# A change to a kernel

A Trainium2 kernel in raw Bass for eight cores. Each change is traced through the code before it is run; then its result is given, and at the end why.

## The inputs

From the reference program:

~~~python
D_MODEL = 1024
BATCH = 8
SEQ = 2048
DEPTH = 4
N_MIXERS = 3
N_A_LAYERS = (DEPTH + 2) // 3
N_B_LAYERS = (DEPTH + 1) // 3
N_C_LAYERS = DEPTH // 3
A_CHUNK = 128
A_GROUPS = 8
A_WIDTH = 3 * D_MODEL
A_GROUP_DIM = A_WIDTH // A_GROUPS
B_WIDTH = D_MODEL
B_WINDOWS = (2, 4, 8, 16)
B_GROUPS = len(B_WINDOWS)
B_GROUP_DIM = B_WIDTH // B_GROUPS
C_WIDTH = D_MODEL
C_KERNEL = 31
MLP_HIDDEN = 4 * D_MODEL
EPS = 1e-6
kernel_name = "interleaved_gmlp_pool_conformer_trunk"
def setup_inputs(seed: int = 0) -> dict:
    key = jax.random.key(seed)
    ks = iter(jax.random.split(key, 32))
    def nrm(shape, scale):
        return jax.random.normal(next(ks), shape, jnp.float32) * scale
    def gain(shape, noise=0.05):
        return 1.0 + nrm(shape, noise)
    na, nb, nc = N_A_LAYERS, N_B_LAYERS, N_C_LAYERS
    return {
        "x": nrm((BATCH, SEQ, D_MODEL), 1.0),
        "norm_mix": gain((DEPTH, D_MODEL)),
        "norm_mlp": gain((DEPTH, D_MODEL)),
        "norm_final": gain((D_MODEL,)),
        "a_w_in": nrm((na, D_MODEL, 2 * A_WIDTH), D_MODEL ** -0.5),
        "a_b_in": nrm((na, 2 * A_WIDTH), 0.01),
        "a_vn_g": gain((na, A_WIDTH)),
        "a_vn_b": nrm((na, A_WIDTH), 0.01),
        "a_w_s": nrm((na, A_GROUPS, A_CHUNK, A_CHUNK), A_CHUNK ** -0.5),
        "a_b_s": gain((na, A_GROUPS, A_CHUNK), 0.1),
        "a_w_out": nrm((na, A_WIDTH, D_MODEL), A_WIDTH ** -0.5),
        "b_w_in": nrm((nb, D_MODEL, B_WIDTH), D_MODEL ** -0.5),
        "b_w_grp": nrm((nb, B_GROUPS, B_GROUP_DIM, B_GROUP_DIM), B_GROUP_DIM ** -0.5),
        "b_b_grp": nrm((nb, B_GROUPS, B_GROUP_DIM), 0.01),
        "b_scale": gain((nb, B_WIDTH), 0.1),
        "b_w_out": nrm((nb, B_WIDTH, D_MODEL), B_WIDTH ** -0.5),
        "c_w_in": nrm((nc, D_MODEL, 2 * C_WIDTH), D_MODEL ** -0.5),
        "c_w_dw": nrm((nc, C_KERNEL, C_WIDTH), C_KERNEL ** -0.5),
        "c_b_dw": nrm((nc, C_WIDTH), 0.01),
        "c_ln_g": gain((nc, C_WIDTH)),
        "c_ln_b": nrm((nc, C_WIDTH), 0.01),
        "c_w_out": nrm((nc, C_WIDTH, D_MODEL), C_WIDTH ** -0.5),
        "m_w1": nrm((DEPTH, D_MODEL, MLP_HIDDEN), D_MODEL ** -0.5),
        "m_w2": nrm((DEPTH, MLP_HIDDEN, D_MODEL), MLP_HIDDEN ** -0.5),
    }
~~~

## The kernel

This version passes the check below. Parts that the changes do not touch are left out, as marked.

~~~python
import numpy as np
from contextlib import ExitStack
import concourse.bass as bass
import concourse.mybir as mybir
from concourse.bass_utils import run_bass_kernel_spmd
F32 = mybir.dt.float32
BF16 = mybir.dt.bfloat16
AF = mybir.ActivationFunctionType
ALU = mybir.AluOpType
D = 1024
KC = 8
AW = 3072
ACJ = 24
HID = 4096
EPS = 1e-6
# ... lines 16 to 22 stand in the diff
    n = 0
    def add(name, ncols):
        nonlocal n
        cols[name] = n
        n += ncols
# ... lines 28 to 30 left out
    add("norm_final", 8)
    for ia in range(2):
        add(f"a_bu{ia}", ACJ)
        add(f"a_vng{ia}", ACJ)
# ... lines 35 to 41 stand in the diff
    return cols, n
PCOLS, NPCOL = _pvec_layout()
def _cols(v):
    v = np.asarray(v, dtype=np.float32).reshape(-1, 128)
    return np.ascontiguousarray(v.T)
def build_pvec(inp):
    pv = np.zeros((128, NPCOL), dtype=np.float32)
# ... lines 49 to 54 left out
    put("norm_final", inp["norm_final"])
    for ia in range(2):
        put(f"a_bu{ia}", inp["a_b_in"][ia][:AW])
        put(f"a_vng{ia}", inp["a_vn_g"][ia])
# ... lines 59 to 70 stand in the diff
        self.at = {}
        self.count = {}
        self.silent = True
    def start(self, silent):
        self.silent = silent
        self.count = {}
    def up(self, sem, *keys, by=1):
        n = self.count.get(sem, 0) + by
        self.count[sem] = n
        for key in keys:
            if self.silent and key in self.at:
                raise ValueError(f"marked twice: {key}")
            self.at[key] = (sem, n)
        return self.sems[sem], by
# ... lines 85 to 92 left out
    def wait_ge(self, key):
        if key is None or self.marks.silent:
            return
        sem, n = self.marks.at[key]
        if self.seen.get(sem, 0) < n:
            self.seen[sem] = n
            self.e.wait_ge(self.marks.sems[sem], n)
class Ring:
    def __init__(self, n):
        self.n = n
# ... lines 103 to 113 stand in the diff
NT = 4
S = 512 * NT
PHASES = ("a0", "m0", "b1", "m1", "c2", "m2", "a3", "m3")
def xv(l, fb=None):
    return 9 * l + (1 if fb is None else 2 + fb)
def build_program():
    nc = bass.Bass("TRN2", target_bir_lowering=False)
    es = ExitStack()
    dram = {}
    def din(name, shape):
        dram[name] = nc.dram_tensor(name, list(shape), F32, kind="ExternalInput").ap()
# ... lines 125 to 129 left out
    din("a_b_s", (2, 8 * 128))
    din("a_w_out", (2, AW, D))
    din("b_w_in", (1, D, D))
    din("b_w_grp", (1, 4, 256, 256))
# ... lines 134 to 139 stand in the diff
    def sb(name, shape, dt, stack=es):
        return stack.enter_context(nc.sbuf_tensor(name, list(shape), dt))
# ... lines 142 to 148 stand in the diff
    sems = {n: es.enter_context(nc.semaphore(n)) for n in sem_names}
    mark = Marks(sems)
    up = mark.up
    xT = sb("xT", (128, KC, S), F32)
    pv = sb("pv", (128, NPCOL), F32)
    ident = sb("ident", (128, 128), F32)
# ... lines 155 to 157 left out
    onesm = sb("onesm", (128, 128), BF16)
    epst = sb("epst", (128, 1), F32)
    ring = [sb(f"ring{i}", (128, SLOT_ELEMS), BF16) for i in range(NSLOT)]
    sqb = [sb(f"rsq{i}", (128, 512), BF16) for i in range(NSQ)]
    sdb = [sb(f"rsd{i}", (128, 512), F32) for i in range(2)]
# ... lines 163 to 169 stand in the diff
    with ExitStack() as ph:
        a_S = sb("a_S", (128, ACJ, 128), F32, ph)
        a_wmb = sb("a_wmb", (128, 8, 128), BF16, ph)
        a_brow = sb("a_brow", (128, AW), BF16, ph)
# ... lines 174 to 185 left out
    with ExitStack() as ph:
        b_pext = [sb(f"b_pext{i}", (128, KC, 528), F32, ph) for i in range(2)]
        b_tA = sb("b_tA", (128, KC, 528), F32, ph)
        b_tB = sb("b_tB", (128, 6, 528), F32, ph)
# ... lines 190 to 206 stand in the diff
    def slot(r, use):
        return r.of.get(use, 0) if mark.silent else r.of[use]
    def bank(use):
        return banks[slot(bank_ring, use)]
    def w_slot(use, a):
        s = ring[slot(w_ring, use)]
        return s[:].rearrange("p (a b) -> p a b", a=a)
    def before(l, mlp):
# ... lines 215 to 222 stand in the diff
    def pe_stat(pe, k):
        bk = pe_take(pe, ("stat", k))
        for kc in range(KC):
            pe.wait_ge(("sq", k, kc))
            keys = [("sq_taken", k, kc)] + ([("stat", k)] if kc == 7 else [])
            pe.e.matmul(bk[:], lhsT=onesm[:], rhs=sqb[slot(sq_ring, (k, kc))][:], start=(kc == 0), stop=(kc == 7)).then_inc(*up("stat_mm", *keys))
    def pe_mlp(pe, l):
        def w1(i):
            fb, tt = divmod(i, NT)
            if fb == 0:
                pe_stat(pe, ("m", l, tt))
            for fc in range(4):
                bk = pe_take(pe, ("w1", l, i, fc))
                pe.wait_ge(("w", "w1", l, fb))
# ... lines 237 to 243 stand in the diff
        def w2(i):
            fb, tt = divmod(i, NT)
            for dc in range(KC):
                bk = pe_take(pe, ("w2", l, i, dc))
# ... lines 248 to 250 left out
                for fc in range(4):
                    mm = pe.e.matmul(bk[:], lhsT=w[:, fc, dc * 128:(dc + 1) * 128], rhs=m_aT[i % 2][:, fc, :],
                                     start=(fc == 0), stop=(fc == 3))
                keys = [("w2", l, i, dc)] + ([("w_used", ("w2", l, fb))] if tt == 3 and dc == 7 else [])
                mm.then_inc(*up("banks", *keys))
# ... lines 256 to 259 left out
            if i > 28:
                pe_after(pe, l, i - 29)
            w2(i)
        pe_after(pe, l, 3)
# ... lines 264 to 273 stand in the diff
                if tt == 0 and vp == 2:
                    for half in range(2):
                        bk = pe_take(pe, ("tr", l, half))
                        pe.wait_ge(("consts",))
# ... lines 278 to 280 left out
                        tr.then_inc(*up("banks", ("tr", l, half)))
                if tt == 0 and vp == 4:
                    for half in range(2):
                        bk = pe_take(pe, ("rs", l, half))
                        pe.wait_ge(("wmf", l, 1))
                        pe.e.matmul(bk[:], lhsT=onesf[:], rhs=a_wmf[:, half * 4:half * 4 + 4, :], start=True, stop=True).then_inc(
                            *up("banks", ("rs", l, half)))
                for c in range(4):
                    bk = pe_take(pe, ("v", l, tt, vp, c))
# ... lines 290 to 296 left out
                    keys = [("v", l, tt, vp, c)] + ([("w_used", ("wv", l, tt, vp))] if c == 3 else [])
# ... lines 298 to 332 left out
        for tt in range(NT):
# ... lines 334 to 345 left out
    def pe_mixer_b(pe, l):
        def p_part(tt):
            for dc in range(KC):
# ... lines 349 to 352 left out
                for kc in range(KC):
                    mm = pe.e.matmul(bk[:], lhsT=w[:, kc, dc % 4 * 128:(dc % 4 + 1) * 128], rhs=hTp[tt % 2][:, kc, :], start=(kc == 0), stop=(kc == 7))
                keys = [("p", tt, dc)] + ([("w_used", ("bi", tt, dc // 4))] if dc % 4 == 3 else [])
                mm.then_inc(*up("banks", *keys))
        def o_part(tt):
            wg = w_slot(("bg", tt), 16)
            for g in range(4):
                for ec in range(2):
                    bk = pe_take(pe, ("g", tt, g, ec))
                    pe.wait_ge(("w", "bg", tt))
                    pe.wait_ge(("pooled", tt, g))
                    for kk in range(2):
                        mm = pe.e.matmul(bk[:], lhsT=wg[:, g * 2 + kk, ec * 128:(ec + 1) * 128], rhs=b_pooled[:, 2 * g + kk, :], start=(kk == 0), stop=(kk == 1))
                    keys = [("g", tt, g, ec)] + ([("w_used", ("bg", tt))] if (g, ec) == (3, 1) else [])
                    mm.then_inc(*up("banks", *keys))
            for dc in range(KC):
                bk = pe_take(pe, ("bo", tt, dc))
# ... lines 370 to 372 left out
                for kc in range(KC):
                    mm = pe.e.matmul(bk[:], lhsT=w[:, kc, dc % 4 * 128:(dc % 4 + 1) * 128], rhs=b_pooled[:, kc, :], start=(kc == 0), stop=(kc == 7))
                keys = [("bo", tt, dc)] + ([("w_used", ("bo", tt, dc // 4))] if dc % 4 == 3 else [])
                mm.then_inc(*up("banks", *keys))
        p_part(0)
        for tt in range(NT):
            if tt + 1 < NT:
                p_part(tt + 1)
# ... lines 381 to 435 stand in the diff
        for l in range(4):
            (pe_mixer_a, pe_mixer_b, pe_mixer_c)[l % 3](pe, l)
            pe_mlp(pe, l)
    def act_root(act, k, tt, v, dst, free):
        for kc in range(KC):
            i, old = sq_ring.take((k, kc))
            if old is not None:
                act.wait_ge(("sq_taken", *old))
            act.wait_ge(("x", kc, tt, v))
            act.e.activation(out=sqb[i][:], in_=xs(kc, tt), func=AF.Square).then_inc(*up("squares", ("sq", k, kc)))
        act.wait_ge(("stat", k))
        act.wait_ge(free)
        act.e.activation(out=dst, in_=bank(("stat", k))[:], func=AF.Sqrt, bias=epst[:, 0:1], scale=1.0).then_inc(
            *up("inv_root", ("root", k), ("drained", ("stat", k))))
    def act_norm(act, k, tt, v):
        i, old = sd_ring.take(k)
        act_root(act, k, tt, v, sdb[i][:], ("sd_used", old) if old is not None else None)
# ... lines 453 to 459 stand in the diff
            fb, tt = divmod(i, NT)
            if fb == 0:
                act_root(act, ("m", l, tt), tt, xv(l), m_rstd[:, tt, :], before(l, True))
            for fc in range(4):
                act.wait_ge(("rl", l, i, fc))
                act.wait_ge(("w2", l, i - 2, 7) if i > 1 else before(l, True))
                act.e.activation(out=m_aT[i % 2][:, fc, :], in_=m_rl[fc % 2][:], func=AF.Square).then_inc(*up("hidden", ("aT", l, i, fc)))
# ... lines 467 to 508 left out
        for tt in range(NT):
# ... lines 510 to 516 left out
    def act_mixer_b(act, l):
        bs = PCOLS["b_scale"]
        def p_part(tt):
            for dc in range(KC):
                act.wait_ge(("p", tt, dc))
                act.wait_ge(("halo", tt))
                act.wait_ge(before(l, False))
                act.e.activation(out=b_pext[tt % 2][:, dc, 16:528], in_=bank(("p", tt, dc))[:], func=AF.Copy).then_inc(
                    *up("p", ("pext", tt, dc), ("drained", ("p", tt, dc))))
        def o_part(tt):
            for g in range(4):
                for ec in range(2):
# ... lines 529 to 531 left out
                    act.e.activation(out=b_pooled[:, oc, :], in_=bank(("g", tt, g, ec))[:], func=AF.Identity, bias=b_bsp[:, oc:oc + 1],
                                     scale=pv[:, bs + oc:bs + oc + 1]).then_inc(*up("grp", ("y2", tt, oc), ("drained", ("g", tt, g, ec))))
        p_part(0)
        for tt in range(NT):
            if tt + 1 < NT:
                p_part(tt + 1)
            if tt + 2 < NT:
                act_norm(act, ("n", l, tt + 2), tt + 2, xv(l - 1, 7))
# ... lines 540 to 590 stand in the diff
        for l in range(4):
            (act_mixer_a, act_mixer_b, act_mixer_c)[l % 3](act, l)
            act_mlp(act, l)
    def dve_norm(dve, k, l, tt, v, dst, free):
        sd = sdb[slot(sd_ring, k)]
        g = PCOLS[f"norm_mix{l}"]
        dve.wait_ge(("root", k))
        dve.e.reciprocal(out=sd[:], in_=sd[:]).then_inc(*up("inv", ("inv", k)))
        dve.wait_ge(("inv", k))
        dve.wait_ge(("pv",))
        dve.wait_ge(free)
        for kc in range(KC):
            dve.wait_ge(("x", kc, tt, v))
            keys = [("h", l, tt, kc)] + ([("sd_used", k)] if kc == 7 else [])
            dve.e.scalar_tensor_tensor(out=dst[:, kc, :], in0=xs(kc, tt), scalar=pv[:, g + kc:g + kc + 1], in1=sd[:], op0=ALU.mult, op1=ALU.mult).then_inc(
                *up("h", *keys))
    def dve_add(dve, use, dc, tt, v):
        dve.wait_ge(use)
        dve.wait_ge(("x", dc, tt, v - 1))
        dve.e.tensor_tensor(out=xs(dc, tt), in0=bank(use)[:], in1=xs(dc, tt), op=ALU.add).then_inc(
# ... lines 611 to 618 stand in the diff
        g = PCOLS["norm_final"]
        dve.wait_ge(("root", k))
        dve.e.reciprocal(out=sd[:], in_=sd[:]).then_inc(*up("inv", ("inv", k)))
        dve.wait_ge(("inv", k))
        for kc in range(KC):
            dve.wait_ge(("x", kc, tt, xv(3, 7)))
            keys = [("y", kc, tt)] + ([("sd_used", k)] if kc == 7 else [])
            dve.e.scalar_tensor_tensor(out=xs(kc, tt), in0=xs(kc, tt), scalar=pv[:, g + kc:g + kc + 1], in1=sd[:], op0=ALU.mult, op1=ALU.mult).then_inc(
                *up("scaled", *keys))
    def dve_mlp(dve, l):
        g = PCOLS[f"norm_mlp{l}"]
        def w1(i):
            fb, tt = divmod(i, NT)
            if fb == 0:
# ... lines 633 to 639 stand in the diff
            for fc in range(4):
                dve.wait_ge(("w1", l, i, fc))
                dve.wait_ge(("inv", ("m", l, tt)))
                dve.wait_ge(("aT", l, i, fc - 2) if fc > 1 else ("aT", l, i - 1, fc + 2) if i else before(l, True))
                dve.e.scalar_tensor_tensor(out=m_rl[fc % 2][:], in0=bank(("w1", l, i, fc))[:], scalar=0.0, in1=m_rstd[:, tt, :], op0=ALU.max, op1=ALU.mult).then_inc(
                    *up("relu", ("rl", l, i, fc), ("drained", ("w1", l, i, fc))))
# ... lines 646 to 676 left out
                        dve.e.scalar_tensor_tensor(out=a_S[:, cj, :], in0=bank(("rs", l, g // 4))[:, g % 4 * 128:(g % 4 + 1) * 128],
                                                   scalar=pv[:, vb + cj:vb + cj + 1], in1=a_bsb[:, g, :], op0=ALU.mult, op1=ALU.add).then_inc(
                            *up("gain_bias", *keys))
# ... lines 680 to 702 left out
        v0 = 0 if l == 0 else xv(l - 1, 7)
# ... lines 704 to 709 left out
        for tt in range(NT):
# ... lines 711 to 719 left out
    def dve_mixer_b(dve, l):
        bg, bs = PCOLS["b_bgrp"], PCOLS["b_scale"]
        v0 = xv(l - 1, 7)
# ... lines 723 to 727 left out
                dve.e.tensor_copy(out=b_pext[tt % 2][:, :, 0:16], in_=b_pext[(tt - 1) % 2][:, :, 512:528]).then_inc(*up("halo", ("halo", tt)))
        def sums(tt):
# ... lines 730 to 741 left out
            for g, src in enumerate((b_tA[:, 0:2, :], b_tB[:, 0:2, :], b_tA[:, 4:6, :], b_tB[:, 4:6, :])):
                wn = B_WINDOWS[g]
                dve.e.scalar_tensor_tensor(out=b_pooled[:, 2 * g:2 * g + 2, :], in0=src[:, :, 16:W], scalar=1.0 / wn, in1=p[:, 2 * g:2 * g + 2, 16:W],
                                           op0=ALU.mult, op1=ALU.subtract).then_inc(*up("pooled", ("pooled" if tt else "pooled_", tt, g)))
                if tt == 0:
# ... lines 747 to 749 left out
                    dve.e.tensor_tensor(out=b_fx[:, :, 0:n], in0=src[:, :, 16:16 + n], in1=invc[:, 0:n].unsqueeze(1).broadcast_to([128, 2, n]), op=ALU.mult).then_inc(
# ... lines 751 to 753 left out
                    dve.e.tensor_tensor(out=b_pooled[:, 2 * g:2 * g + 2, 0:n], in0=b_fx[:, :, 0:n], in1=p[:, 2 * g:2 * g + 2, 16:16 + n], op=ALU.subtract).then_inc(
                        *up("pooled", ("pooled", 0, g), ("fixed", g)))
        dve.wait_ge(before(l, False))
        dve.e.tensor_tensor(out=b_bsp[:], in0=pv[:, bg:bg + 8], in1=pv[:, bs:bs + 8], op=ALU.mult).then_inc(*up("bsp", ("bsp",)))
        halo(0)
        for tt in range(NT):
            sums(tt)
            if tt + 1 < NT:
                halo(tt + 1)
            if tt + 2 < NT:
                dve_norm(dve, ("n", l, tt + 2), l, tt + 2, v0, hTp[tt % 2], ("p", tt, 7))
# ... lines 765 to 840 stand in the diff
            (dve_mixer_a, dve_mixer_b, dve_mixer_c)[l % 3](dve, l)
            dve_mlp(dve, l)
    def load(pool, use, src, shape):
        a, b = shape
        i, old = w_ring.take(use)
        if old is not None:
            pool.wait_ge(("w_used", old))
        if a * b == SLOT_ELEMS:
            dst = ring[i][:].rearrange("p (a b) -> p a b", a=a)
        else:
            dst = ring[i][:, 0:a * b].rearrange("p (a b) -> p a b", a=a)
        pool.e.dma_start(out=dst, in_=src, max_dma_last_dim=8192).then_inc(*up("w_in%d" % i, ("w", *use), by=16))
    def rows(w, lo, hi):
        return w[:, lo:hi].rearrange("(kc p) f -> p kc f", p=128)
# ... lines 855 to 873 left out
        for tt in range(NT):
# ... lines 875 to 881 left out
    def pool_mixer_b(pool, l):
# ... lines 883 to 886 left out
        for tt in range(NT):
            if tt + 1 < NT:
                p_part(tt + 1)
            load(pool, ("bg", tt), dram["b_w_grp"][0].rearrange("g (kk p) e -> p (g kk) e", p=128), (8, 256))
# ... lines 891 to 906 stand in the diff
        pool.e.memset(onesm[:], 1.0 / D).then_inc(*up("consts"))
        pool.e.memset(epst[:], EPS).then_inc(*up("consts"))
        pool.wait_ge(("onesf",))
        pool.e.affine_select(out=ident[:], in_=onesf[:], pattern=[[1, 128]], compare_op=ALU.is_equal, fill=0.0, base=0, channel_multiplier=-1).then_inc(
# ... lines 911 to 918 left out
    def sp_program(e):
        sp = Engine(e, mark)
        def load_x(tt, after):
            sp.wait_ge(after)
            for h in range(2):
                sp.e.dma_start(out=xT[:, h * 4:h * 4 + 4, tt * 512:(tt + 1) * 512],
                               in_=dram["x"][h * 512:(h + 1) * 512, tt * 512:(tt + 1) * 512].rearrange("(kc p) s -> p kc s", p=128)).then_inc(
# ... lines 926 to 939 left out
        for tt in range(NT):
# ... lines 941 to 944 left out
        for tt in range(NT):
# ... lines 946 to 964 left out
WEIGHTS = ("a_w_in", "a_b_in", "a_w_s", "a_w_out", "b_w_in", "b_w_grp", "b_w_out", "c_w_in", "c_w_out", "m_w1", "m_w2")
def kernel(**inputs):
    x = np.asarray(inputs["x"], dtype=np.float32)
# ... lines 968 to 973 stand in the diff
    return np.stack([np.ascontiguousarray(np.asarray(r["out"], dtype=np.float32).T) for r in res.results], axis=0)
~~~

## The check

Each version is built for the chip and then run in the instruction-level simulator with its race detector on. The run must end, and the outputs must be finite and agree with the reference within bounds. A version can fail by a data race, a semaphore race, a deadlock, NaN or inf, wrong values, a read of memory that it has not written, or a refusal by the build. The simulator fills memory that was never written with NaN and refuses most reads of bytes that still belong to an earlier tile.

## Change 1, to the kernel above

~~~diff
--- before.py
+++ after.py
@@ -16,7 +16,7 @@
 B_WINDOWS = (2, 4, 8, 16)
 CK = 31
 NSLOT = 5
-NSQ = 6
+NSQ = 5
 SLOT_ELEMS = 4096
 def _pvec_layout():
     cols = {}
@@ -35,7 +35,6 @@
         add(f"a_vnb{ia}", ACJ)
     add("b_bgrp", 8)
     add("b_scale", 8)
-    add("c_wdw", CK * 8)
     add("c_bdw", 8)
     add("c_lng", 8)
     add("c_lnb", 8)
@@ -59,12 +58,21 @@
         put(f"a_vnb{ia}", inp["a_vn_b"][ia])
     put("b_bgrp", np.asarray(inp["b_b_grp"][0]).reshape(-1))
     put("b_scale", inp["b_scale"][0])
-    wdw = np.asarray(inp["c_w_dw"][0], dtype=np.float32).reshape(CK, 8, 128)
-    pv[:, PCOLS["c_wdw"]:PCOLS["c_wdw"] + CK * 8] = wdw.transpose(2, 1, 0).reshape(128, 8 * CK)
     put("c_bdw", inp["c_b_dw"][0])
     put("c_lng", inp["c_ln_g"][0])
     put("c_lnb", inp["c_ln_b"][0])
     return pv
+def build_toep(w_dw):
+    w = np.asarray(w_dw, dtype=np.float32).reshape(CK, 8, 4, 32)
+    out = np.zeros((4, 32, 8, 2, 32, 32), dtype=np.float32)
+    for t in range(32):
+        for to in range(32):
+            k0, k1 = CK - 1 - to + t, t - to - 2
+            if 0 <= k0 < CK:
+                out[:, t, :, 0, :, to] = w[k0].transpose(1, 0, 2)
+            if 0 <= k1 < CK:
+                out[:, t, :, 1, :, to] = w[k1].transpose(1, 0, 2)
+    return np.ascontiguousarray(out.reshape(128, 8, 2 * 32 * 32))
 class Marks:
     def __init__(self, sems):
         self.sems = sems
@@ -103,11 +111,12 @@
         self.of = {}
         self.restart()
     def restart(self):
-        self.i = 0
+        self.order = list(range(self.n))
         self.held = [None] * self.n
-    def take(self, use):
-        slot = self.i % self.n
-        self.i += 1
+    def take(self, use, among=None):
+        slot = next(s for s in self.order if among is None or s in among)
+        self.order.remove(slot)
+        self.order.append(slot)
         old, self.held[slot] = self.held[slot], use
         self.of[use] = slot
         return slot, old
@@ -134,6 +143,7 @@
     din("b_w_out", (1, D, D))
     din("c_w_in", (1, D, 2 * D))
     din("c_w_out", (1, D, D))
+    din("toep", (128, 8, 2048))
     din("m_w1", (4, D, HID))
     din("m_w2", (4, HID, D))
     out_d = nc.dram_tensor("out", [D, S], F32, kind="ExternalOutput").ap()
@@ -142,7 +152,7 @@
     sem_names = ["x_in%d" % i for i in range(8)] + ["pv_in", "consts", "invc", "banks", "stat_mm", "squares", "inv_root",
                  "inv", "h", "mh", "relu", "hidden", "x_sum", "sel", "brow", "masked", "wmb", "gain_bias", "gelu_v", "v_stat",
                  "aggr", "v_root", "v_inv", "v_norm", "gelu_u", "gate", "gated", "bsp", "halo", "p", "sums", "pooled", "grp",
-                 "identb", "taps", "sig", "glu", "conv", "conv_sq", "mean", "var", "cinv", "cent", "z", "scaled"]
+                 "sig", "glu", "yT", "clear", "spread", "spread_p", "toep0", "toep1", "conv", "conv2", "acc", "mean", "var", "cinv", "cent", "z", "scaled"]
     sem_names += ["w_in%d" % i for i in range(NSLOT)]
     sem_names += ["%s%d" % (n, i) for i in range(2) for n in ("ws_in", "bs_in", "bv_in")]
     sem_names += ["out%d" % i for i in range(16)]
@@ -163,7 +173,7 @@
     hTp = [sb(f"hTp{i}", (128, KC, 512), BF16) for i in range(2)]
     banks = [es.enter_context(nc.psum_tensor(f"bank{i}", [128, 512], F32)) for i in range(8)]
     with ExitStack() as ph:
-        m_hT = sb("m_hT", (128, KC, S), BF16, ph)
+        h_all = hTp + [sb(f"m_hT{i}", (128, KC, 512), BF16, ph) for i in (2, 3)]
         m_aT = [sb(f"m_aT{i}", (128, 4, 512), BF16, ph) for i in range(2)]
         m_rl = [sb(f"m_rl{i}", (128, 512), F32, ph) for i in range(2)]
         m_rstd = sb("m_rstd", (128, NT, 512), F32, ph)
@@ -190,17 +200,17 @@
         b_pooled = sb("b_pooled", (128, KC, 512), BF16, ph)
         b_bsp = sb("b_bsp", (128, 8), F32, ph)
         b_fx = sb("b_fx", (128, 2, 16), F32, ph)
-    CW = 544
     with ExitStack() as ph:
-        c_identb = sb("c_identb", (128, 128), BF16, ph)
-        c_yext = sb("c_yext", (128, KC, CW), BF16, ph)
-        c_dg = [sb(f"c_dg{i}", (128, CK, 128), BF16, ph) for i in range(2)]
-        c_acc = [sb(f"c_acc{i}", (128, KC, 512), F32, ph) for i in range(2)]
-        c_msq = sb("c_msq", (128, 512), F32, ph)
+        c_reg = sb("c_reg", (128, 32768), BF16, ph)
+        c_y = sb("c_y", (128, 2, 512), BF16, ph)
         c_sg = [sb(f"c_sg{i}", (128, 512), F32, ph) for i in range(2)]
-        c_mean = sb("c_mean", (128, 512), F32, ph)
-        c_rstd = sb("c_rstd", (128, 512), F32, ph)
-        c_nr = [sb(f"c_nr{i}", (128, 512), F32, ph) for i in range(2)]
+        c_rs1 = sb("c_rs1", (128, 512), F32, ph)
+    c_yT = [c_reg[:, 16384 + dc * 2048:16384 + (dc + 1) * 2048].rearrange("p (b c) -> p b c", c=32) for dc in range(KC)]
+    c_acc = [c_reg[:, dc * 4096:(dc + 1) * 4096].bitcast(F32) for dc in range(KC)]
+    c_rs = [c_y[:].rearrange("p a b -> p (a b)").bitcast(F32), c_rs1[:]]
+    c_mean = [sdb[0], sdb[1]]
+    c_nr = c_sg
+    c_cT = [h[:].rearrange("p a b -> p (a b)").bitcast(F32) for h in hTp]
     bank_ring, w_ring, sq_ring, sd_ring = Ring(8), Ring(NSLOT), Ring(NSQ), Ring(2)
     def xs(kc, tt):
         return xT[:, kc, tt * 512:(tt + 1) * 512]
@@ -215,8 +225,8 @@
         if mlp:
             return ("x", 7, 3, xv(l))
         return ("x", 7, 3, xv(l - 1, 7)) if l else None
-    def pe_take(pe, use):
-        i, old = bank_ring.take(use)
+    def pe_take(pe, use, among=None):
+        i, old = bank_ring.take(use, among)
         if old is not None:
             pe.wait_ge(("drained", old))
         return banks[i]
@@ -237,7 +247,7 @@
                 pe.wait_ge(("mh", l, tt, 7))
                 w = w_slot(("w1", l, fb), 8)
                 for kc in range(KC):
-                    mm = pe.e.matmul(bk[:], lhsT=w[:, kc, fc * 128:(fc + 1) * 128], rhs=m_hT[:, kc, tt * 512:(tt + 1) * 512],
+                    mm = pe.e.matmul(bk[:], lhsT=w[:, kc, fc * 128:(fc + 1) * 128], rhs=h_all[tt][:, kc, :],
                                      start=(kc == 0), stop=(kc == 7))
                 keys = [("w1", l, i, fc)] + ([("w_used", ("w1", l, fb))] if tt == 3 and fc == 3 else [])
                 mm.then_inc(*up("banks", *keys))
@@ -264,10 +274,8 @@
     def pe_after(pe, l, tt):
         if l == 3:
             pe_stat(pe, ("f", 3, tt))
-        elif tt < ahead(l + 1):
+        elif tt < 2:
             pe_stat(pe, ("n", l + 1, tt))
-    def ahead(l):
-        return 1 if l == 2 else 2
     def pe_mixer_a(pe, l):
         def v_part(tt):
             for vp in range(6):
@@ -381,55 +389,76 @@
             if tt + 2 < NT:
                 pe_stat(pe, ("n", l, tt + 2))
             o_part(tt)
+    LOW, HIGH = (0, 1, 2, 3), (4, 5, 6, 7)
     def pe_mixer_c(pe, l):
-        def front_a(tt):
+        def glu(tt):
             for dc in range(KC):
                 for n in ("ca", "cg"):
                     bk = pe_take(pe, (n, tt, dc))
-                    pe.wait_ge(("w", n, tt, dc // 4))
+                    pe.wait_ge(("w", n, dc // 4))
                     pe.wait_ge(("h", l, tt, 7))
-                    w = w_slot((n, tt, dc // 4), 8)
+                    w = w_slot((n, dc // 4), 8)
                     for kc in range(KC):
-                        mm = pe.e.matmul(bk[:], lhsT=w[:, kc, dc % 4 * 128:(dc % 4 + 1) * 128], rhs=hTp[0][:, kc, :], start=(kc == 0), stop=(kc == 7))
-                    keys = [(n, tt, dc)] + ([("w_used", (n, tt, dc // 4))] if dc % 4 == 3 else [])
-                    mm.then_inc(*up("banks", *keys))
-        def front_b(tt):
-            for dc in range(KC):
-                bk = pe_take(pe, ("cv", tt, dc))
-                pe.wait_ge(("taps", tt, dc))
-                pe.wait_ge(("glu", tt, dc))
-                for k in range(CK):
-                    mm = pe.e.matmul(bk[:], lhsT=c_dg[dc % 2][:, k, :], rhs=c_yext[:, dc, 2 + k:514 + k], start=(k == 0), stop=(k == CK - 1))
-                mm.then_inc(*up("banks", ("cv", tt, dc)))
-            bm = pe_take(pe, ("cm", tt))
-            bq = pe_take(pe, ("cq", tt))
-            for dc in range(KC):
-                for bk, n in ((bm, "cm"), (bq, "cq")):
-                    pe.wait_ge(("sq", (n, tt), dc))
-                    keys = [("sq_taken", (n, tt), dc)] + ([(n, tt)] if dc == 7 else [])
-                    pe.e.matmul(bk[:], lhsT=onesm[:], rhs=sqb[slot(sq_ring, ((n, tt), dc))][:], start=(dc == 0), stop=(dc == 7)).then_inc(
-                        *up("stat_mm", *keys))
+                        mm = pe.e.matmul(bk[:], lhsT=w[:, kc, dc % 4 * 128:(dc % 4 + 1) * 128], rhs=hTp[tt % 2][:, kc, :], start=(kc == 0), stop=(kc == 7))
+                    mm.then_inc(*up("banks", (n, tt, dc)))
+        def conv(dc):
+            y = c_yT[dc]
+            pe.wait_ge(("spread", dc, 1))
+            pe.wait_ge(("spread", dc, 3))
+            pe.wait_ge(("yT", 3, dc))
+            for j in range(4):
+                bk = pe_take(pe, ("cv", dc, j), LOW)
+                for c in range(8):
+                    w0, w1 = (w_slot((n, dc % 2), 32)[:, j * 8 + c, :] for n in ("ca", "cg"))
+                    pe.e.matmul(bk[:, c * 64:(c + 1) * 64], lhsT=w0, rhs=y[:, :, j * 8 + c], start=True, stop=False)
+                    mm = pe.e.matmul(bk[:, c * 64 + 1:(c + 1) * 64], lhsT=w1, rhs=y[:, 0:63, j * 8 + c], start=False, stop=True)
+                keys = [("w_used", (n, dc % 2)) for n in ("ca", "cg")] if j == 3 and dc > 5 else []
+                mm.then_inc(*up("banks", ("cv", dc, j), *keys))
+        def stat(bm, bq, tt, dc):
+            for bk, n in ((bm, "cm"), (bq, "cq")):
+                pe.wait_ge(("sq", (n, tt), dc))
+                keys = [("sq_taken", (n, tt), dc)] + ([(n, tt)] if dc == 7 else [])
+                pe.e.matmul(bk[:], lhsT=onesm[:], rhs=sqb[slot(sq_ring, ((n, tt), dc))][:], start=(dc == 0), stop=(dc == 7)).then_inc(
+                    *up("stat_mm", *keys))
+        def back0():
+            bks = [pe_take(pe, ("co", 0, dc)) for dc in range(KC)]
+            for kc in range(KC):
+                pe.wait_ge(("z", 0, kc))
+                for dc in range(KC):
+                    pe.wait_ge(("w", "co", dc // 4))
+                    w = w_slot(("co", dc // 4), 8)
+                    mm = pe.e.matmul(bks[dc][:], lhsT=w[:, kc, dc % 4 * 128:(dc % 4 + 1) * 128], rhs=hTp[0][:, kc, :], start=(kc == 0), stop=(kc == 7))
+                    if kc == 7:
+                        mm.then_inc(*up("banks", ("co", 0, dc)))
         def back(tt):
-            z = hTp[0] if tt == 3 else hTp[1]
             for dc in range(KC):
                 bk = pe_take(pe, ("co", tt, dc))
-                pe.wait_ge(("w", "co", tt, dc // 4))
                 pe.wait_ge(("z", tt, 7))
-                w = w_slot(("co", tt, dc // 4), 8)
+                w = w_slot(("co", dc // 4), 8)
                 for kc in range(KC):
-                    mm = pe.e.matmul(bk[:], lhsT=w[:, kc, dc % 4 * 128:(dc % 4 + 1) * 128], rhs=z[:, kc, :], start=(kc == 0), stop=(kc == 7))
-                keys = [("co", tt, dc)] + ([("w_used", ("co", tt, dc // 4))] if dc % 4 == 3 else [])
+                    mm = pe.e.matmul(bk[:], lhsT=w[:, kc, dc % 4 * 128:(dc % 4 + 1) * 128], rhs=hTp[tt % 2][:, kc, :], start=(kc == 0), stop=(kc == 7))
+                keys = [("co", tt, dc)] + ([("w_used", ("co", dc // 4))] if tt == 3 and dc % 4 == 3 else [])
                 mm.then_inc(*up("banks", *keys))
-        front_a(0)
-        pe_stat(pe, ("n", l, 1))
-        front_b(0)
-        for tt in range(NT):
-            if tt + 1 < NT:
-                front_a(tt + 1)
-                if tt + 2 < NT:
-                    pe_stat(pe, ("n", l, tt + 2))
-                front_b(tt + 1)
-            back(tt)
+        glu(0)
+        pe_stat(pe, ("n", l, 2))
+        glu(1)
+        pe_stat(pe, ("n", l, 3))
+        glu(2)
+        glu(3)
+        held = [(pe_take(pe, ("cm", tt), HIGH), pe_take(pe, ("cq", tt), HIGH)) for tt in range(2)]
+        for dc in range(KC + 2):
+            if dc < KC:
+                conv(dc)
+            if dc > 1:
+                for tt in range(2):
+                    stat(*held[tt], tt, dc - 2)
+        back0()
+        for tt in (2, 3):
+            bm, bq = pe_take(pe, ("cm", tt)), pe_take(pe, ("cq", tt))
+            for dc in range(KC):
+                stat(bm, bq, tt, dc)
+            back(tt - 1)
+        back(3)
     def pe_program(e):
         pe = Engine(e, mark)
         pe.wait_ge(("consts",))
@@ -453,7 +482,7 @@
     def act_after(act, l, tt):
         if l == 3:
             act_norm(act, ("f", 3, tt), tt, xv(3, 7))
-        elif tt < ahead(l + 1):
+        elif tt < 2:
             act_norm(act, ("n", l + 1, tt), tt, xv(l, 7))
     def act_mlp(act, l):
         def w1(i):
@@ -540,51 +569,63 @@
             o_part(tt)
     def act_mixer_c(act, l):
         bd, lg, lb = PCOLS["c_bdw"], PCOLS["c_lng"], PCOLS["c_lnb"]
-        def front_a(tt):
+        def glu(tt):
             for dc in range(KC):
                 act.wait_ge(("cg", tt, dc))
                 act.wait_ge(("glu", tt, dc - 2) if dc > 1 else ("glu", tt - 1, dc + 6) if tt else before(l, False))
                 act.e.activation(out=c_sg[dc % 2][:], in_=bank(("cg", tt, dc))[:], func=AF.Sigmoid).then_inc(
                     *up("sig", ("sig", tt, dc), ("drained", ("cg", tt, dc))))
-        def front_b(tt, lt):
-            for dc in range(KC):
-                act.wait_ge(("cv", tt, dc))
-                act.wait_ge(("cent", tt - 2, dc) if tt > 1 else before(l, False))
-                act.e.activation(out=c_acc[tt % 2][:, dc, :], in_=bank(("cv", tt, dc))[:], func=AF.Identity, bias=pv[:, bd + dc:bd + dc + 1], scale=1.0).then_inc(
-                    *up("conv", ("conv", tt, dc), ("drained", ("cv", tt, dc))))
-                if lt is not None:
-                    if dc == 0:
-                        ln_root(lt)
-                    ln_chunk(lt, dc)
-            for dc in range(KC):
-                for n, func in (("cm", AF.Copy), ("cq", AF.Square)):
-                    i, old = sq_ring.take(((n, tt), dc))
-                    act.wait_ge(("sq_taken", *old))
-                    act.wait_ge(("conv", tt, dc))
-                    act.e.activation(out=sqb[i][:], in_=c_acc[tt % 2][:, dc, :], func=func).then_inc(*up("squares", ("sq", (n, tt), dc)))
+        def evict(dc):
+            for j in (0, 1):
+                act.wait_ge(("cv", dc, j))
+                act.wait_ge(("acc", dc - 2) if dc > 1 else ("cg", 2 + dc, 7))
+                act.e.activation(out=c_cT[dc % 2].rearrange("p (b c) -> p c b", c=32)[:, j * 8:(j + 1) * 8, :],
+                                 in_=bank(("cv", dc, j))[:].rearrange("p (c b) -> p c b", b=64), func=AF.Copy).then_inc(
+                    *up("conv", ("cT", dc, j), ("drained", ("cv", dc, j))))
+        def stat(tt, dc):
+            for n, func in (("cm", AF.Identity), ("cq", AF.Square)):
+                i, old = sq_ring.take(((n, tt), dc))
+                act.wait_ge(("sq_taken", *old))
+                act.wait_ge(("acc", dc))
+                act.e.activation(out=sqb[i][:], in_=c_acc[dc][:, tt * 512:(tt + 1) * 512], func=func, bias=pv[:, bd + dc:bd + dc + 1], scale=1.0).then_inc(
+                    *up("squares", ("sq", (n, tt), dc)))
+        def moments(tt):
             act.wait_ge(("cm", tt))
-            act.wait_ge(("cent", tt - 1, 7) if tt else before(l, False))
-            act.e.activation(out=c_mean[:], in_=bank(("cm", tt))[:], func=AF.Copy).then_inc(*up("mean", ("mean", tt), ("drained", ("cm", tt))))
+            act.wait_ge(("cent", tt - 2, 7) if tt > 1 else ("sd_used", ("n", l, 3)))
+            act.e.activation(out=c_mean[tt % 2][:], in_=bank(("cm", tt))[:], func=AF.Copy).then_inc(*up("mean", ("drained", ("cm", tt))))
+            act.wait_ge(("cq", tt))
+            act.wait_ge(("nr", tt - 2, 7) if tt > 1 else ("yT", 3, 7))
+            act.e.activation(out=c_rs[tt % 2], in_=bank(("cq", tt))[:], func=AF.Copy).then_inc(*up("mean", ("mean", tt), ("drained", ("cq", tt))))
         def ln_root(tt):
             act.wait_ge(("var", tt))
-            act.e.activation(out=c_rstd[:], in_=c_rstd[:], func=AF.Sqrt, bias=epst[:, 0:1], scale=1.0).then_inc(*up("inv_root", ("c_root", tt)))
+            act.e.activation(out=c_rs[tt % 2], in_=c_rs[tt % 2], func=AF.Sqrt, bias=epst[:, 0:1], scale=1.0).then_inc(*up("inv_root", ("c_root", tt)))
         def ln_chunk(tt, dc):
-            z = hTp[0] if tt == 3 else hTp[1]
             act.wait_ge(("nr", tt, dc))
-            act.wait_ge(("cg", 3, 7) if tt == 3 else ("co", tt - 1, 7) if tt else None)
-            act.e.activation(out=z[:, dc, :], in_=c_nr[dc % 2][:], func=AF.Silu, bias=pv[:, lb + dc:lb + dc + 1], scale=pv[:, lg + dc:lg + dc + 1]).then_inc(
+            act.wait_ge(("co", tt - 2, 7) if tt > 1 else ("acc", 7))
+            act.e.activation(out=hTp[tt % 2][:, dc, :], in_=c_nr[dc % 2][:], func=AF.Silu, bias=pv[:, lb + dc:lb + dc + 1], scale=pv[:, lg + dc:lg + dc + 1]).then_inc(
                 *up("z", ("z", tt, dc)))
-        front_a(0)
-        act_norm(act, ("n", l, 1), 1, xv(l - 1, 7))
-        front_b(0, None)
-        for tt in range(NT - 1):
-            front_a(tt + 1)
-            if tt + 2 < NT:
-                act_norm(act, ("n", l, tt + 2), tt + 2, xv(l - 1, 7))
-            front_b(tt + 1, tt)
-        ln_root(3)
-        for dc in range(KC):
-            ln_chunk(3, dc)
+        glu(0)
+        act_norm(act, ("n", l, 2), 2, xv(l - 1, 7))
+        glu(1)
+        act_norm(act, ("n", l, 3), 3, xv(l - 1, 7))
+        glu(2)
+        glu(3)
+        for dc in range(KC + 1):
+            if dc < KC:
+                evict(dc)
+            if dc > 0:
+                for tt in range(2):
+                    stat(tt, dc - 1)
+        moments(0)
+        moments(1)
+        for tt in range(NT):
+            ln_root(tt)
+            for dc in range(KC):
+                ln_chunk(tt, dc)
+                if tt in (1, 2):
+                    stat(tt + 1, dc)
+            if tt in (1, 2):
+                moments(tt + 1)
     def act_program(e):
         act = Engine(e, mark)
         act.wait_ge(("consts",))
@@ -611,8 +652,8 @@
             *up("x_sum", ("x", dc, tt, v), ("drained", use)))
     def dve_after(dve, l, tt):
         if l < 3:
-            if tt < ahead(l + 1):
-                dve_norm(dve, ("n", l + 1, tt), l + 1, tt, xv(l, 7), hTp[tt % 2], None)
+            if tt < 2:
+                dve_norm(dve, ("n", l + 1, tt), l + 1, tt, xv(l, 7), hTp[tt], ("w1", l, 28 + tt, 3))
             return
         k = ("f", 3, tt)
         sd = sdb[slot(sd_ring, k)]
@@ -633,7 +674,7 @@
                 dve.wait_ge(before(l, True))
                 for kc in range(KC):
                     dve.wait_ge(("x", kc, tt, xv(l)))
-                    dve.e.tensor_scalar(out=m_hT[:, kc, tt * 512:(tt + 1) * 512], in0=xs(kc, tt), scalar1=pv[:, g + kc:g + kc + 1], scalar2=None, op0=ALU.mult).then_inc(
+                    dve.e.tensor_scalar(out=h_all[tt][:, kc, :], in0=xs(kc, tt), scalar1=pv[:, g + kc:g + kc + 1], scalar2=None, op0=ALU.mult).then_inc(
                         *up("mh", ("mh", l, tt, kc)))
                 dve.wait_ge(("root", ("m", l, tt)))
                 dve.e.reciprocal(out=m_rstd[:, tt, :], in_=m_rstd[:, tt, :]).then_inc(*up("inv", ("inv", ("m", l, tt))))
@@ -765,76 +806,85 @@
             for dc in range(KC):
                 dve_add(dve, ("bo", tt, dc), dc, tt, xv(l))
     def dve_mixer_c(dve, l):
-        wd = PCOLS["c_wdw"]
+        bd = PCOLS["c_bdw"]
         v0 = xv(l - 1, 7)
-        def taps(tt, dc):
-            dve.wait_ge(("cv", tt, dc - 2) if dc > 1 else ("cv", tt - 1, dc + 6) if tt else before(l, False))
-            dve.wait_ge(("identb",))
-            col = wd + dc * CK
-            dve.e.tensor_tensor(out=c_dg[dc % 2][:], in0=c_identb[:].unsqueeze(1).broadcast_to([128, CK, 128]),
-                                in1=pv[:, col:col + CK].unsqueeze(2).broadcast_to([128, CK, 128]), op=ALU.mult).then_inc(*up("taps", ("taps", tt, dc)))
-        def front_a(tt):
-            if tt == 0:
-                dve.e.memset(c_yext[:, :, 0:32], 0.0).then_inc(*up("halo", ("c_halo", 0)))
-            else:
-                dve.wait_ge(("glu", tt - 1, 7))
-                dve.wait_ge(("cv", tt - 1, 7))
-                dve.e.tensor_copy(out=c_yext[:, :, 0:32], in_=c_yext[:, :, 512:544]).then_inc(*up("halo", ("c_halo", tt)))
-            dve.wait_ge(("c_halo", tt))
+        def glu(tt):
             for dc in range(KC):
                 dve.wait_ge(("ca", tt, dc))
                 dve.wait_ge(("sig", tt, dc))
-                dve.e.tensor_tensor(out=c_yext[:, dc, 32:CW], in0=bank(("ca", tt, dc))[:], in1=c_sg[dc % 2][:], op=ALU.mult).then_inc(
+                dve.wait_ge(("yT", tt, dc - 2) if dc > 1 else ("yT", tt - 1, dc + 6) if tt else None)
+                dve.e.tensor_tensor(out=c_y[:, dc % 2, :], in0=bank(("ca", tt, dc))[:], in1=c_sg[dc % 2][:], op=ALU.mult).then_inc(
                     *up("glu", ("glu", tt, dc), ("drained", ("ca", tt, dc))))
-        def front_b(tt, lt):
-            for dc in range(KC):
-                if dc + 2 < KC:
-                    taps(tt, dc + 2)
-                if lt is not None:
-                    if dc == 0:
-                        ln_head(lt)
-                    ln_chunk(lt, dc)
-            dve.wait_ge(("cq", tt))
-            dve.e.tensor_copy(out=c_rstd[:], in_=bank(("cq", tt))[:]).then_inc(*up("var", ("msq_in", tt), ("drained", ("cq", tt))))
+                dve.wait_ge(("glu", tt, dc))
+                dve.e.transpose(out=c_yT[dc][:, tt * 16:(tt + 1) * 16, :].rearrange("p b c -> p (b c)"), in_=c_y[:, dc % 2, :]).then_inc(*up("yT", ("yT", tt, dc)))
+        def clear(i):
+            dve.wait_ge(("cg", 3, 3 + 4 * i))
+            for n in ("ca", "cg"):
+                dve.e.memset(w_slot((n, i), 32).rearrange("p a b -> p (a b)").bitcast(F32), 0.0).then_inc(*up("clear", ("clear", n, i)))
+        def spread(dc, q):
+            lo, hi = 32 * q, 32 * q + 32
+            for part, n in enumerate(("ca", "cg")):
+                dve.wait_ge(("toep", dc))
+                dve.wait_ge(("clear", n, dc % 2))
+                dve.wait_ge(("cv", dc - 2, 3) if dc > 1 else None)
+                src = w_slot(("toep", dc), 4)[lo:hi, 2 * (dc % 2) + part, :].rearrange("p (c t) -> p c t", t=32)
+                keys = [("spread", dc, q)] if part else []
+                dve.e.tensor_copy(out=w_slot((n, dc % 2), 32)[lo:hi, :, lo:hi], in_=src).then_inc(*up("spread", *keys))
+        def evict(dc):
+            for j in (2, 3):
+                dve.wait_ge(("cv", dc, j))
+                dve.e.tensor_copy(out=c_cT[dc % 2].rearrange("p (b c) -> p c b", c=32)[:, j * 8:(j + 1) * 8, :],
+                                  in_=bank(("cv", dc, j))[:].rearrange("p (c b) -> p c b", b=64)).then_inc(
+                    *up("conv2", ("cT", dc, j), ("drained", ("cv", dc, j))))
+            dve.wait_ge(("cT", dc, 1))
+            dve.wait_ge(("cT", dc, 3))
+            dve.e.transpose(out=c_acc[dc], in_=c_cT[dc % 2]).then_inc(*up("acc", ("acc", dc)))
         def ln_head(tt):
+            rs, tmp = c_rs[tt % 2], c_nr[0]
             dve.wait_ge(("mean", tt))
-            dve.e.tensor_tensor(out=c_msq[:], in0=c_mean[:], in1=c_mean[:], op=ALU.mult).then_inc(*up("var", ("mm", tt)))
+            dve.wait_ge(("z", tt - 1, 6) if tt else None)
+            dve.e.tensor_tensor(out=tmp[:], in0=c_mean[tt % 2][:], in1=c_mean[tt % 2][:], op=ALU.mult).then_inc(*up("var", ("mm", tt)))
             dve.wait_ge(("mm", tt))
-            dve.e.tensor_tensor(out=c_rstd[:], in0=c_rstd[:], in1=c_msq[:], op=ALU.subtract).then_inc(*up("var", ("var", tt)))
+            dve.e.tensor_tensor(out=rs, in0=rs, in1=tmp[:], op=ALU.subtract).then_inc(*up("var", ("var", tt)))
             dve.wait_ge(("c_root", tt))
-            dve.e.reciprocal(out=c_rstd[:], in_=c_rstd[:]).then_inc(*up("cinv", ("cinv", tt)))
+            dve.e.reciprocal(out=rs, in_=rs).then_inc(*up("cinv", ("cinv", tt)))
         def ln_chunk(tt, dc):
             nr = c_nr[dc % 2]
-            dve.wait_ge(("conv", tt, dc))
+            dve.wait_ge(("acc", dc))
             dve.wait_ge(("mean", tt))
+            dve.wait_ge(("var", tt))
             dve.wait_ge(("z", tt, dc - 2) if dc > 1 else ("z", tt - 1, dc + 6) if tt else None)
-            dve.e.tensor_tensor(out=nr[:], in0=c_acc[tt % 2][:, dc, :], in1=c_mean[:], op=ALU.subtract).then_inc(*up("cent", ("cent", tt, dc)))
+            dve.e.scalar_tensor_tensor(out=nr[:], in0=c_acc[dc][:, tt * 512:(tt + 1) * 512], scalar=pv[:, bd + dc:bd + dc + 1], in1=c_mean[tt % 2][:],
+                                       op0=ALU.add, op1=ALU.subtract).then_inc(*up("cent", ("cent", tt, dc)))
             dve.wait_ge(("cent", tt, dc))
             dve.wait_ge(("cinv", tt))
-            dve.e.tensor_tensor(out=nr[:], in0=nr[:], in1=c_rstd[:], op=ALU.mult).then_inc(*up("cent", ("nr", tt, dc)))
+            dve.e.tensor_tensor(out=nr[:], in0=nr[:], in1=c_rs[tt % 2], op=ALU.mult).then_inc(*up("cent", ("nr", tt, dc)))
         def back(tt):
             for dc in range(KC):
                 dve_add(dve, ("co", tt, dc), dc, tt, xv(l))
         dve.wait_ge(before(l, False))
-        dve.e.tensor_copy(out=c_identb[:], in_=ident[:]).then_inc(*up("identb", ("identb",)))
-        taps(0, 0)
-        taps(0, 1)
-        front_a(0)
-        dve_norm(dve, ("n", l, 1), l, 1, v0, hTp[0], ("cg", 0, 7))
-        front_b(0, None)
-        for tt in range(NT):
-            if tt + 1 < NT:
-                taps(tt + 1, 0)
-                taps(tt + 1, 1)
-                front_a(tt + 1)
-                if tt + 2 < NT:
-                    dve_norm(dve, ("n", l, tt + 2), l, tt + 2, v0, hTp[0], ("cg", tt + 1, 7))
-                front_b(tt + 1, tt)
-                if tt + 2 == NT:
-                    ln_head(3)
-                    for dc in range(KC):
-                        ln_chunk(3, dc)
-            back(tt)
+        glu(0)
+        dve_norm(dve, ("n", l, 2), l, 2, v0, hTp[0], ("cg", 0, 7))
+        glu(1)
+        dve_norm(dve, ("n", l, 3), l, 3, v0, hTp[1], ("cg", 1, 7))
+        glu(2)
+        glu(3)
+        for i in range(2):
+            clear(i)
+            spread(i, 2)
+            spread(i, 3)
+        for dc in range(KC):
+            evict(dc)
+            if dc + 2 < KC:
+                spread(dc + 2, 2)
+                spread(dc + 2, 3)
+        for tt in range(NT):
+            ln_head(tt)
+            if tt:
+                back(tt - 1)
+            for dc in range(KC):
+                ln_chunk(tt, dc)
+        back(3)
     def dve_program(e):
         dve = Engine(e, mark)
         for l in range(4):
@@ -891,16 +941,38 @@
             for h in range(2):
                 load(pool, ("bo", tt, h), rows(dram["b_w_out"][0], h * 512, h * 512 + 512), (8, 512))
     def pool_mixer_c(pool, l):
-        def front_a(tt):
+        for h in range(2):
             for n, o in (("ca", 0), ("cg", D)):
-                for h in range(2):
-                    load(pool, (n, tt, h), rows(dram["c_w_in"][0], o + h * 512, o + h * 512 + 512), (8, 512))
-        front_a(0)
-        for tt in range(NT):
-            if tt + 1 < NT:
-                front_a(tt + 1)
-            for h in range(2):
-                load(pool, ("co", tt, h), rows(dram["c_w_out"][0], h * 512, h * 512 + 512), (8, 512))
+                load(pool, (n, h), rows(dram["c_w_in"][0], o + h * 512, o + h * 512 + 512), (8, 512))
+        i, old = w_ring.take(("toep", 0))
+        pool.wait_ge(("w_used", old))
+        for dc in range(KC):
+            w_ring.of[("toep", dc)] = i
+        def toep(dc):
+            pool.wait_ge(("spread", dc - 2, 1) if dc > 1 else None)
+            pool.wait_ge(("spread", dc - 2, 3) if dc > 1 else None)
+            pool.e.dma_start(out=ring[i][:, dc % 2 * 2048:(dc % 2 + 1) * 2048], in_=dram["toep"][:, dc, :], max_dma_last_dim=8192).then_inc(
+                *up("toep%d" % (dc % 2), ("toep", dc), by=16))
+        def spread(dc, q):
+            lo, hi = 32 * q, 32 * q + 32
+            for part, n in enumerate(("ca", "cg")):
+                pool.wait_ge(("toep", dc))
+                pool.wait_ge(("clear", n, dc % 2))
+                pool.wait_ge(("cv", dc - 2, 3) if dc > 1 else None)
+                src = w_slot(("toep", dc), 4)[lo:hi, 2 * (dc % 2) + part, :].rearrange("p (c t) -> p c t", t=32)
+                keys = ([("spread", dc, q)] + ([("w_used", ("toep", 0))] if dc == 7 else [])) if part else []
+                if q == 0:
+                    keys = keys[:1]
+                pool.e.tensor_copy(out=w_slot((n, dc % 2), 32)[lo:hi, :, lo:hi], in_=src).then_inc(*up("spread_p", *keys))
+        toep(0)
+        toep(1)
+        for dc in range(KC):
+            spread(dc, 0)
+            spread(dc, 1)
+            if dc + 2 < KC:
+                toep(dc + 2)
+        for h in range(2):
+            load(pool, ("co", h), rows(dram["c_w_out"][0], h * 512, h * 512 + 512), (8, 512))
     def pool_program(e):
         pool = Engine(e, mark)
         pool.e.memset(onesf[:], 1.0).then_inc(*up("consts", ("onesf",)))
@@ -968,6 +1040,7 @@
     shared = {n: np.ascontiguousarray(np.asarray(inputs[n], dtype=np.float32)) for n in WEIGHTS}
     shared["a_b_s"] = np.ascontiguousarray(np.asarray(inputs["a_b_s"], dtype=np.float32)).reshape(2, 8 * 128)
     shared["pvec"] = build_pvec(inputs)
+    shared["toep"] = build_toep(np.asarray(inputs["c_w_dw"])[0])
     nc = build_program()
     maps = [dict(shared, x=np.ascontiguousarray(x[i].T)) for i in range(N_CORES)]
     res = run_bass_kernel_spmd(nc, maps, core_ids=list(range(N_CORES)))
~~~

### Trace

1. Hunks, in order.
   - `NSQ` 6→5. Columns `c_wdw` leave `pv`. `build_toep` gives a (128, 8, 2048) input.
   - `Ring.take` becomes least-recently-used with an optional `among`. Semaphores: `identb`, `taps`, `conv_sq` go; `yT`, `clear`, `spread`, `spread_p`, `toep0/1`, `conv2`, `acc` come.
   - `m_hT` becomes `h_all` = `hTp` plus two buffers.
   - Mixer C buffers: `c_reg`, with `c_acc` over `c_yT`; `c_rs[0]` over `c_y`, `c_mean` over `sdb`, `c_nr` over `c_sg`, `c_cT` over `hTp`.
   - `pe_take` takes `among`; `ahead` becomes 2 everywhere.
   - Mixer C is rewritten on PE, ACT, DVE and Pool; `toep` joins the inputs.

2. Space. C before: 256+8704+15872+32768+2048+4096+2048+2048+4096 = 71936 B per partition. After: 65536+2048+4096+2048 = 73728, so +1792. The base loses 248·4 = 992 and one 1024 B square buffer, so −2016. The C peak falls by 224 B, and the MLP stack shrinks by 16 KiB.

3. Arithmetic of the convolution. Before, output s took `c_yext[2+k+s]` with data at 32, so tap k met y[s−30+k]. In one 32-block, k = 30−to+t, which is `k0`; from the previous block t−32 = to−30+k gives k = t−to−2, which is `k1`. `w[k0].transpose(1,0,2)` is (4,8,32), matching `out[:, t, :, 0, :, to]`. Partition is 32q+t; a slot viewed as (128, 32, 128) receives `[lo:hi, :, lo:hi]`, block diagonal, for each channel c. The DVE transpose works in 32×32 blocks, so `c_yT[dc]` holds [32q+t, b, c]. The output is bank[32q+to, c·64+b]; eviction scatters it to b·32+c; the fp32 transpose yields [32q+c, 32b+to], channel by time. Layout agrees.

4. PSUM bits. Eight channel groups share one bank, each with `start=True` on 64 columns and then `start=False` on columns 1..63. Does the next group's start spoil a previous one? The Trainium skill's PSUM page says a start clears bits over the bank, not data, and an add happens where the bit is set. Each pair is finished before the next starts, so the add lands on freshly set bits and finished columns keep their data. Column c·64 is written by no matmul with `stop=True`; that page says `last_mm` has no observable effect. Sound.

5. Banks. Four takes among `HIGH` move each bank to the end, so four distinct banks hold cm0, cq0, cm1, cq1; `conv` uses `LOW` only, bank j again for each dc, after `drained` of ("cv", dc−1, j). ACT evicts j 0,1 and DVE j 2,3, so no bank is read by both. `back0` takes all eight: the LOW ones drained by the evictions of dc 7, HIGH by `moments(0)` and `moments(1)`.

6. `c_acc` over `c_yT`. `c_acc[4]` covers `c_yT[0..1]`, and `c_acc[7]` covers `c_yT[6..7]`. Could a transpose overwrite y still needed? `evict(7)` waits ("cv",7,3), the last read of `c_yT[7]`; `evict(4)` is later than conv 1. Closed.

7. `c_cT` over `hTp`. ACT's first writes wait ("cg",2,7) and ("cg",3,7), the last reads of each half. DVE's `evict(dc)` waits only `cv(dc,j)`; has the transpose of dc−2 finished reading that buffer? DVE issues `spread(dc,3)` after that transpose; `conv(dc)` waits ("spread",dc,3); DVE then waits cv(dc,2). The skill calls the VectorE queue strict FIFO and has a held-off next op, so the increment comes after the transpose. ACT waits ("acc",dc−2) itself. ACT and DVE write interleaved but disjoint columns (c 0..15 and 16..31).

8. Weight slots. Loads take five slots: ca0, cg0, ca1, cg1, toep. `clear(i)` waits ("cg",3,3+4i), the last matmul on half i, and covers the whole slot, so off-diagonals are zero. Spreads wait toep, clear and ("cv",dc−2,3). `co` halves reuse ca0 and cg0 after ("cv",6,3), where `w_used` is marked once each (dc 6 for index 0, dc 7 for 1). The toep slot's `w_used` is marked only by Pool, while DVE reads partitions 64..127 too: can the MLP load overwrite those? The LRU order gives ca1 first, whose `w_used` is cv(7,3); that matmul waits ("spread",7,3) from DVE, and Pool passes that wait before reaching the toep slot. Closed.

9. toep semaphores. Even dc use `toep0`, odd `toep1`. `toep(dc+2)` waits both ("spread",dc,1) and ("spread",dc,3), whose engines already waited toep(dc), so no two DMAs on one semaphore overlap. Pool increments `spread_p`, DVE `spread`; likewise `conv` and `conv2`: one engine each. "Marked twice" does not occur: q==0 drops the second key.

10. Square ring of 5. In iteration dc ACT produces four squares of dc−1; the fourth needs the third of dc−2 taken. PE takes those after `conv(dc)`, which needs only the evictions of dc−1, the spreads and ("yT", 3, dc). For dc = 8, stat 6 needs no conv. No cycle. In `act_root` eight squares already exceeded six slots, and the PE reaches that stat without later ACT work.

11. Tail ordering. DVE: head 0, chunks 0, head 1, back 0, chunks 1, head 2, back 1, and so on. For head 1, ACT's `ln_root(1)` follows z(0,7), satisfied by chunks 0. PE's cm2/cq2 banks need co(0,0), co(0,1) drained by back 0, before chunks 1. The last two banks of `back(1)` are cm2/cq2, drained by `moments(2)`, which needs cent and nr(0,7). The same pattern holds for tt 3. `back(3)` needs z(3,7), which needs only chunks 3. No deadlock.

12. Remaining aliases. `c_mean` waits ("sd_used",("n",l,3)), which follows norm 2 on DVE; reuse waits cent(tt−2,7). `c_rs[0]` waits yT(3,7), then nr(tt−2,7). `tmp` is `c_nr[0]`: the head waits z(tt−1,6), and chunk 0 waits var(tt). z into `hTp` waits acc 7, then co(tt−2,7). The bias is now added in the two statistics and in `cent`, the same for all three.

13. `h_all`. The next layer's norm into `hTp[tt]` waits ("w1",l,28+tt,3), the last read of that buffer (fb 7). `mh` waits before(l,True), after every mixer matmul. For layer 2 the norms for tt 0,1 are now issued in all three `after` functions, and C issues 2 and 3 on all three engines in the same place, with frees ("cg",0,7) and ("cg",1,7).

14. Operands. Pool and DVE copies start at partitions 0, 32, 64 and 96 with source and destination alike; Pool touches no PSUM; the casting toep DMA is on Pool. The skill does not give dtypes for the 32×32 transpose; the fp32 one stays a small doubt, with the missing stop of column 0.

15. Nothing traced fails. The riskiest new access is DVE's write to `c_cT` in `evict`, closed by `pe.wait_ge(("spread", dc, 3))` ahead of the matmuls it waits for. The forecast is a pass.

Verdict before the run: it passes the check (chance of passing: 77 in 100).

### Result

The version passed the check. It also gave the right result on a Trainium2 chip.

## Why change 1 passed

A near version deadlocked:

~~~text
DeadlockException: Deadlock detected!
simulate(): machine quiescent with 5 timeline(s) still parked — deadlock:
  Core 0: PE waits for ACT, ACT waits for PE.
  Core 0: PE is stuck at I-21608 (EventSemaphore, just before kernel.py:430): z (Sem156) is 3 and must be >= 4. ACT I-2390 (Activation, kernel.py:605) would add 1, but comes 3 instructions after I-2387, where ACT is stuck; 28 more instructions would add to it.
  Core 0: ACT is stuck at I-2387 (EventSemaphore, just before kernel.py:590): stat_mm (Sem112) is 192 and must be >= 193. PE I-21656 (Matmult, kernel.py:421) would add 1, but comes 48 instructions after I-21608, where PE is stuck; 159 more instructions would add to it.
[cut]
~~~

From that version to this one:

~~~diff
--- before.py
+++ after.py
@@ -623,8 +623,8 @@
             for dc in range(KC):
                 ln_chunk(tt, dc)
-                if tt < 2:
-                    stat(tt + 2, dc)
-            if tt < 2:
-                moments(tt + 2)
+                if tt in (1, 2):
+                    stat(tt + 1, dc)
+            if tt in (1, 2):
+                moments(tt + 1)
     def act_program(e):
         act = Engine(e, mark)
~~~

The change could most easily have broken in the tail of mixer C, where ACT fills five square slots (`NSQ = 5`) that PE empties. PE runs `back0()`, which waits for ("z", 0, kc) for every kc, and only then takes the squares of tt 2. ACT gets a sixth slot only when PE has taken the first, through `act.wait_ge(("sq_taken", *old))`.

The line that keeps it right is `if tt in (1, 2):` with `stat(tt + 1, dc)`. The squares of tt 2 are made beside the chunks of tt 1, after z(0, 7) is issued. PE can then finish `back0()` and take them, since those statistics precede `back(1)`. The squares of tt 3 likewise come after z(1, 7).

The near version called `stat(tt + 2, dc)` beside the chunks of tt 0. Three chunks give z = 3, and the sixth square waits for `stat_mm` 193. Before the tail there are 20 statistics of 8 matmuls and 32 for tt 0 and 1, 192 in all, so 193 is the first square of tt 2. PE stands in `back0()` at z 4, ahead of that matmul. The rule, that each queue runs in order and a wait holds what follows, comes from the code and the message.

The trace in hindsight. The forecast was right. Step 11 came nearest to deciding it: it follows the banks and z through the tail and says "No deadlock". It does not count square slots there. Step 10 counts them in the convolution loop and for `act_root`, not in the tail, so the wait that stopped the near version was never traced; the fourth square of a chunk does need the third of the chunk before, as stated. The claim in step 10 that PE "reaches that stat without later ACT work" is given without a trace. The two doubts of step 14, the fp32 transpose and the missing stop of column 0, are settled by the pass of the check and the right result on the chip.

To carry over. When one engine fills a small ring of buffers early for another, count the slots filled before the consumer's first take, and check that the consumer is not first waiting for a later instruction of the filling engine.
